# A change to a kernel

A Trainium2 kernel in raw Bass. Each change is traced through the code before it is run; then its result is given, and at the end why.

## The inputs

From the reference program:

~~~python
D_MODEL = 1024
BATCH = 1
SEQ = 256
DEPTH = 2
N_EVEN = (DEPTH + 1) // 2
N_ODD = DEPTH // 2
A_WIDTH = D_MODEL // 2
A_HEADS = 4
A_HEAD_DIM = A_WIDTH // A_HEADS
MLSTM_CHUNK = 128
CONV_WIDTH = 5
B_WIDTH = D_MODEL - A_WIDTH
B_GROUPS = 4
B_GROUP_DIM = B_WIDTH // B_GROUPS
SGU_CHUNK = 128
AB_IN = 4 * A_WIDTH + 4 * A_HEADS + 2 * B_WIDTH
C_HEADS = 16
C_NOPE = 64
C_ROPE = 32
C_V = 64
Q_LORA = 384
KV_LORA = 256
C_IN = Q_LORA + KV_LORA + C_ROPE
ROPE_BASE = 10000.0
Q_BLOCK = 128
D_FF = 4 * D_MODEL
EPS = 1e-6
DEPTH_2 = 1
N_HEADS = 16
HEAD_DIM = D_MODEL // N_HEADS
N_MIXERS = 2
CHUNK = 64
LEFT_CHUNKS = 8
BAND = (LEFT_CHUNKS + 1) * CHUNK
REL_CLIP = 128
N_REL = (CHUNK - 1) + REL_CLIP + 1
D_FF_2 = int(math.ceil(D_MODEL * 8 / 3 / 256) * 256)
N_A_LAYERS = (DEPTH_2 + N_MIXERS - 1) // N_MIXERS
RMS_EPS = 1e-6
_drawn_inputs = setup_inputs
def setup_inputs(seed=0):
    out = dict(first_inputs(seed))
    for name, value in second_inputs(seed + 1).items():
        if name != "x":
            out[name + "_2"] = value
    return out
def setup_inputs(seed=0):
    import zlib
    import numpy as np
    out = dict(_drawn_inputs(seed))
    spreads = {}
    factors = {'ab_norm': 2.903,
     'ab_head_g': 7.141,
     'ab_v_g': 7.022,
     'ab_bs': 7.614,
     'c_norm': 8.0,
     'c_q_g': 8.0,
     'c_kv_g': 8.0,
     'g_pre_mix_2': 3.263,
     'g_post_mix_2': 3.514,
     'g_pre_ffn_2': 3.67,
     'g_post_ffn_2': 4.847}
    for name, (base, spread) in spreads.items():
        noise = np.random.default_rng([zlib.crc32(name.encode()), seed]).standard_normal(out[name].shape)
        drawn = base * np.exp(spread * noise) if base else spread * noise
        out[name] = __import__('jax').numpy.asarray(drawn.astype(out[name].dtype))
    for name, factor in factors.items():
        out[name] = (out[name] * factor).astype(out[name].dtype)
    return out
~~~

## The kernel

This version passes the check below. Parts that the changes do not touch are left out, as marked.

~~~python
import math
from contextlib import ExitStack
import concourse.bass as bass
import numpy as np
from concourse import mybir
F32 = mybir.dt.float32
F32R = mybir.dt.float32r
I32 = mybir.dt.int32
ALU = mybir.AluOpType
ACT = mybir.ActivationFunctionType
AX = mybir.AxisListType
P = 128
D = 1024
KB = D // P
S = 256
TB = S // P
PIECE = 2048
RING = 3
EPS = 1e-6
NEG = -1.0e30
A_W, A_H, A_D, TAPS = 512, 4, 128, 5
PAD = (TAPS - 1) // 2
B_W, B_G = 512, 4
C_H, C_NOPE, C_ROPE, C_V = 16, 64, 32, 64
C_QK = C_NOPE + C_ROPE
HALF = C_ROPE // 2
Q_LORA, KV_LORA = 384, 256
C_IN = Q_LORA + KV_LORA + C_ROPE
CH = 256
D_FF = 4096
FC = D_FF // CH
H2, HD2, CHUNK = 16, 64, 64
REL_CLIP = 128
N_REL = CHUNK - 1 + REL_CLIP + 1
EXT = 384
D_FF2 = 2816
GC = D_FF2 // CH
P_QK, P_VA, P_VB, P_U, P_OA, P_AOUT = 0, 4, 6, 8, 10, 12
P_FFN0 = 16
P_CIN = P_FFN0 + 2 * FC
P_UQ = P_CIN + 3
P_UKV = P_UQ + 3
P_COUT = P_UKV + 2
P_FFN1 = P_COUT + 4
P_V2 = P_FFN1 + 2 * FC
P_QK2 = P_V2 + 4
P_O2 = P_QK2 + 8
P_GLU = P_O2 + 4
PIECES = P_GLU + 3 * GC
QK_ORDER = (0, 2, 1, 3)
T_AB, T_AMIX, T_FFN0, T_C, T_LAT, T_CMIX, T_FFN1, T_2, T_2MIX, T_GLU = range(10)
# ... lines 52 to 59 left out
JOBS = {}
# ... lines 61 to 65 left out
    JOBS[_name] = (sum(v[1] for v in JOBS.values()), _n, _w)
JOB_AT = {name: i for i, name in enumerate(JOBS)}
SS_ACT = ["ab0", "ab1", "ffn00", "ffn01", "c0", "c1", "cq0", "ckv0", "cq1", "ckv1", "ffn10", "ffn11", "fin0", "fin1",
          "pre0", "pre1", "pm0", "pm1", "glu0", "glu1", "pf0", "pf1"]
SQUARED = ("ffn00", "ffn01", "ffn10", "ffn11")
# ... lines 71 to 76 stand in the diff
PI_2 = float(np.float32(round((TWO_PI - PI_1) * 2 ** 20) / 2 ** 20))
PI_3 = TWO_PI - PI_1 - PI_2
ROUND = 1.5 * 2.0 ** 23
PI_IN = 3.1415925
def build(nc, d, out):
    ctx = ExitStack()
    with ctx:
        def sb(name, shape, dt=F32):
            return ctx.enter_context(nc.sbuf_tensor(name, shape, dt))
        def sem(name):
            return ctx.enter_context(nc.semaphore(name))
        psum = ctx.enter_context(nc.psum_tensor("psum", [P, 8, 512], F32))
        raw = sb("raw", [P, RING, PIECE])
        w_hi = sb("w_hi", [P, RING, PIECE], F32R)
        w_lo = sb("w_lo", [P, RING, PIECE], F32R)
        x = sb("x", [P, TB, D])
        xn = sb("xn", [P, TB, D])
# ... lines 94 to 98 left out
        g_hi = sb("g_hi", [P, 3, 2 * S], F32R)
        g_lo = sb("g_lo", [P, 3, 2 * S], F32R)
        ident = sb("ident", [P, P])
# ... lines 102 to 199 left out
        pm_row = c2(D)
        pf_row = c2(D)
# ... lines 202 to 207 left out
        piece_used = sem("piece_used")
# ... lines 209 to 225 left out
        dve_step = sem("dve_step")
# ... lines 227 to 231 left out
        ss_act = sem("ss_act")
        ss_dve = sem("ss_dve")
        rstd_ready = sem("rstd_ready")
        x_ready = sem("x_ready")
        xn_ready = sem("xn_ready")
# ... lines 237 to 243 stand in the diff
        gates_ready = sem("gates_ready")
        rows_turned = sem("rows_turned")
# ... lines 246 to 308 left out
        for first, c0 in ((P_VA, 1024), (P_OA, 1536), (P_U, w_uv0), (P_VB, w_uv0 + B_W)):
            for j in range(2):
                SRC[first + j] = cols_of(ab_w, 4 * j, 4 * j + 4, c0, c0 + 512)
        for first, w in ((P_AOUT, d["ab_w_out"][0]), (P_COUT, d["c_w_out"][0]), (P_O2, d["w_o_2"][0])):
# ... lines 313 to 315 left out
        for j, (k0, k1) in enumerate(((0, 3), (3, 6), (6, 8))):
# ... lines 317 to 327 left out
        def width(n):
            if n in SRC:
                return SRC[n].shape[1] * SRC[n].shape[2]
            return PIECE
# ... lines 332 to 351 left out
        def bank(b, n=1):
            return psum[:, b:b + n, :].rearrange("p b c -> p (b c)")
# ... lines 354 to 387 left out
        def _(sp):
# ... lines 389 to 395 left out
            def ffn(first, w1, w2):
                w1v = w1.rearrange("(k p) n -> p k n", p=P)
                w2v = w2.rearrange("(k p) n -> p k n", p=P)
                load(first, first % RING, w1v[:, :, 0:CH], a=KB)
                with sp.Fori(0, (FC - 1) // 3) as i:
                    for j in range(3):
                        n = first + 1 + 2 * j
                        load(n + 6 * i, n % RING, w1v[:, :, bass.ds((3 * i + j + 1) * CH, CH)], a=KB)
                        load(n + 1 + 6 * i, (n + 1) % RING, w2v[:, bass.ds((3 * i + j) * 2, 2), :], a=2)
                n = first + 2 * FC - 1
                load(n, n % RING, w2v[:, 2 * FC - 2:2 * FC, :], a=2)
            def glu(first):
# ... lines 408 to 448 left out
            for tb in range(TB):
                for half in range(2):
                    cs = slice(half * 512, (half + 1) * 512)
# ... lines 452 to 457 left out
            def step(ins):
                steps[0] += 1
                ins.then_inc(pool_step, 1)
                pool.wait_ge(pool_step, steps[0])
# ... lines 462 to 523 left out
        def _(act):
            steps = [0]
            def step(ins):
                steps[0] += 1
                ins.then_inc(act_step, 1)
                act.wait_ge(act_step, steps[0])
            def hi(n):
                if n >= PIECES:
                    return
                act.wait_ge(arrived[n % RING], 16 * (n // RING + 1))
                if n >= RING:
                    act.wait_ge(piece_used, n - RING + 1)
                for dst, src in zip(views(n, w_hi, False), views(n, raw, True)):
                    ins = act.activation(dst, src, ACT.Copy)
                ins.then_inc(hi_ready, 1)
            def hi_quarter(n, c):
                if c == 0:
                    act.wait_ge(arrived[n % RING], 16 * (n // RING + 1))
                    act.wait_ge(piece_used, n - RING + 1)
                cs = slice(c * PIECE // 4, (c + 1) * PIECE // 4)
# ... lines 544 to 546 left out
            def hi_loop(n0, i):
                slot = n0 % RING
                act.wait_ge(arrived[slot], 16 * (n0 // RING + 1) + 32 * i)
                act.wait_ge(piece_used, n0 - RING + 1 + 6 * i)
                act.activation(w_hi[:, slot, :], raw[:, slot, :], ACT.Copy).then_inc(hi_ready, 1)
            def turn(t, *part_of):
# ... lines 553 to 558 stand in the diff
                                             scale=1.0 if g is None else g)
                    ins.then_inc(h_hi_ready, 1)
            def mix_hi(t, q, pv, b):
                act.wait_ge(pv, 4 * q + 4)
                act.activation(mix_part(t, q, h_hi, g_hi), bank(b), ACT.Copy).then_inc(h_hi_ready, 1)
            sums = [0]
            def squares(src, c, scale=1.0):
                if sums[0]:
                    act.wait_ge(ss_act, sums[0])
# ... lines 568 to 576 stand in the diff
                act.activation(r_row[:, :], bank(b)[:, 0:S], ACT.Copy).then_inc(row_ready, 1)
            def rs(name, i=0):
                c = JOBS[name][0] + i
                return rstd[:, c:c + 1]
# ... lines 581 to 583 left out
            act.activation(cols[:, 0:KB], bank(0)[:, 0:KB], ACT.Copy).then_inc(cols_ready, 1)
            act.wait_ge(cols_ready, 1)
            for c in range(2):
                turn(T_AB, 2 * c, 2 * c + 2)
                act.wait_ge((first_half, arrived[0])[c], 16)
                cs = slice(c * PIECE // 2, (c + 1) * PIECE // 2)
                act.activation(w_hi[:, 0, cs], raw[:, 0, cs], ACT.Copy).then_inc((hi_half, hi_ready)[c], 1)
# ... lines 591 to 633 left out
            def decay_of(u):
# ... lines 635 to 637 left out
                at = back * A_H + h
# ... lines 639 to 647 left out
            act.wait_ge(piece_used, P_U + 2)
# ... lines 649 to 653 left out
            act.wait_ge(piece_used, P_OA + 2)
            for tb in range(TB):
                act.activation(oa[:, tb, :], bank(6 + tb), ACT.Sigmoid, scale=rs(f"ab{tb}")).then_inc(evac_oa, 1)
# ... lines 657 to 660 left out
            for j in range(1, 3):
                hi(P_AOUT + j + RING)
            act.wait_ge(trig_in, 1)
            act.activation(trig[:, :, :, :], ang2[:, :, :, :], ACT.Sin).then_inc(trig_ready, 1)
# ... lines 665 to 671 stand in the diff
                        act.wait_ge(g_lo_ready, hb + c - 2)
                    act.activation(g_act[:, r, :], bank(4 + r), ACT.Relu).then_inc(act_out, 1)
                    act.wait_ge(act_out, hb + c + 1)
                    act.activation(g_hi[:, r, :], g_act[:, r, :], ACT.Square).then_inc(g_hi_ready, 1)
                hidden(0, 0, first)
                hi(first + RING)
                def chunk(c, j, i):
                    n = first + 1 + 2 * j
                    hidden(c + 1, (j + 1) % 3, n + 6 * i)
                    if isinstance(i, int):
                        hi(n + 6 * i + RING)
                        hi(n + 6 * i + 1 + RING)
                    else:
                        hi_loop(n + RING, i)
                        hi_loop(n + 1 + RING, i)
                for j in range(3):
                    chunk(j, j, 0)
                with act.Fori(1, (FC - 1) // 3) as i:
                    for j in range(3):
                        chunk(3 * i + j, j, i)
# ... lines 692 to 698 stand in the diff
            for tb in range(TB):
                if tb == 0:
                    act.wait_ge(cin_half, 1)
                else:
                    act.wait_ge(piece_used, P_CIN + 3)
# ... lines 704 to 707 left out
            for j in range(3):
                act.wait_ge(piece_used, P_UQ + j + 1)
# ... lines 710 to 717 left out
            for j in range(2):
                act.wait_ge(piece_used, P_UKV + j + 1)
# ... lines 720 to 753 left out
            mix_hi(T_CMIX, 3, at_pv[0], 7)
            for j in range(3):
                hi(P_COUT + j + RING)
# ... lines 757 to 763 stand in the diff
            for n in range(2):
                act.wait_ge(piece_used, P_V2 + 2 * n + 2)
# ... lines 766 to 796 left out
            for p in range(6, H2 // 2 + 1):
# ... lines 798 to 801 left out
                    copy_pt(h)
# ... lines 803 to 818 stand in the diff
            row_out(2, 0)
            hb, first = 2 * FC, P_GLU
# ... lines 821 to 823 left out
            def glu_hi(c, r):
                act.wait_ge(mul_out, hb + c + 1)
                act.activation(g_hi[:, r, :], g_mul[:, r, :], ACT.Copy).then_inc(g_hi_ready, 1)
# ... lines 827 to 830 left out
            def glu_chunk(c, j, i):
                n = first + 2 + 3 * j
                silu_glu(c + 1, (j + 1) % 2)
                ahead = hi if isinstance(i, int) else hi_loop
                a = (lambda k: (n + 6 * i + k + RING,)) if isinstance(i, int) else (lambda k: (n + k + RING, i))
                ahead(*a(0))
                glu_hi(c + 1, (j + 1) % 2)
                ahead(*a(1))
                ahead(*a(2))
            for j in range(2):
                glu_chunk(j, j, 0)
            with act.Fori(1, (GC - 1) // 2 - 1) as i:
                for j in range(2):
                    glu_chunk(2 * i + j, j, i)
# ... lines 845 to 851 stand in the diff
            def step(ins):
                steps[0] += 1
                ins.then_inc(dve_step, 1)
                dve.wait_ge(dve_step, steps[0])
            def lo(n):
                if n >= PIECES:
                    return
                dve.wait_ge(hi_ready, n + 1)
                for dst, src, high in zip(views(n, w_lo, False), views(n, raw, True), views(n, w_hi, False)):
                    ins = dve.tensor_tensor(dst, src, high, ALU.subtract)
                ins.then_inc(lo_ready, 1)
# ... lines 863 to 869 stand in the diff
                    ins.then_inc(lo_ready, 1)
            def lo_loop(n0, i):
                slot = n0 % RING
                dve.wait_ge(hi_ready, n0 + 1 + 6 * i)
                dve.tensor_tensor(w_lo[:, slot, :], raw[:, slot, :], w_hi[:, slot, :], ALU.subtract)\
                    .then_inc(lo_ready, 1)
            def turn(t, *part_of):
                part_of = part_of or (None,)
                for at, q in list(enumerate(PAIRS[t]))[slice(*part_of)]:
                    dve.wait_ge(h_hi_ready, t_base(t) + at + 1)
                    for k in range(2 * q, min(2 * q + 2, T_BLOCKS[t])):
                        g = gain(t, k)
                        ins = dve.scalar_tensor_tensor(
                            out=h_lo[:, k, :], in0=bank(4 + q)[:, (k % 2) * S:(k % 2 + 1) * S],
                            scalar=1.0 if g is None else g, in1=h_hi[:, k, :], op0=ALU.mult, op1=ALU.subtract)
                    ins.then_inc(h_lo_ready, 1)
            def rs(name, i=0):
                c = JOBS[name][0] + i
# ... lines 888 to 907 stand in the diff
                        .then_inc(diag_ready, 1)
# ... lines 909 to 913 left out
            for c in range(2):
                turn(T_AB, 2 * c, 2 * c + 2)
                cs = slice(c * PIECE // 2, (c + 1) * PIECE // 2)
# ... lines 917 to 922 left out
            rs_wait("ab1")
# ... lines 924 to 1012 left out
            def unit_out(u):
# ... lines 1014 to 1016 left out
                at = back * A_H + h
# ... lines 1018 to 1064 left out
            c1 = JOBS["ha"][0]
# ... lines 1066 to 1070 left out
            for tb in range(TB):
                dve.tensor_tensor(xn[:, tb, 0:A_W], hsum[:, tb, :], oa[:, tb, :], ALU.mult).then_inc(xn_ready, 1)
# ... lines 1073 to 1076 left out
            n0 = S - N_REL
# ... lines 1078 to 1089 left out
            for c in (PI_1, PI_2, PI_3):
                step(dve.scalar_tensor_tensor(out=ang[:, :, :], in0=turns[:, :, :], scalar=-c, in1=ang[:, :, :],
                                              op0=ALU.mult, op1=ALU.add))
            step(dve.tensor_scalar(ang2[:, 1, :, :], ang[:, :, :], PI_IN, -PI_IN, ALU.min, ALU.max))
            step(dve.tensor_scalar(ang[:, :, :], ang[:, :, :], math.pi / 2, None, ALU.add))
# ... lines 1095 to 1105 stand in the diff
                    dve.tensor_tensor(g_mul[:, r, :], g_act[:, r, :], g_act[:, r, :], ALU.mult).then_inc(mul_out, 1)
                    dve.wait_ge(mul_out, hb + c + 1)
                    dve.wait_ge(g_hi_ready, hb + c + 1)
# ... lines 1109 to 1111 left out
                lo(first + RING)
                def chunk(c, j, i):
                    n = first + 1 + 2 * j
# ... lines 1115 to 1133 stand in the diff
                dve.tensor_tensor(t[0], first, cos, ALU.mult)
                dve.tensor_tensor(t[1], second, sin, ALU.mult)
# ... lines 1136 to 1140 left out
            for tb in range(TB):
                rs_wait(f"ckv{tb}")
# ... lines 1143 to 1155 left out
            dve.wait_ge(turned, turned_base(T_LAT) + 3)
            qv = q_tok[:, :, :].rearrange("p t (h e) -> p t h e", h=C_H)
            cs = [trig[:, i].unsqueeze(2).to_broadcast([P, TB, C_H, HALF]) for i in range(2)]
# ... lines 1159 to 1193 left out
            for i in range(C_H + 1):
# ... lines 1195 to 1199 left out
                if 7 <= i < 15:
                    lo_quarter(P_COUT + 1 + (i - 7) // 4, (i - 7) % 4)
# ... lines 1202 to 1212 stand in the diff
                rs_wait(f"fin{tb}")
                for half in range(2):
                    cs = slice(half * 512, (half + 1) * 512)
                    dve.scalar_tensor_tensor(out=x[:, tb, cs], in0=x[:, tb, cs], scalar=rs(f"fin{tb}"),
                                             in1=fin_row[:, cs], op0=ALU.mult, op1=ALU.mult).then_inc(x_ready, 1)
            rs_wait("pre1")
            c0, c1 = JOBS["fin0"][0], JOBS["pre0"][0]
# ... lines 1220 to 1238 left out
            for j in range(8):
# ... lines 1240 to 1242 left out
                dve.wait_ge(piece_used, P_QK2 + j + 1)
# ... lines 1244 to 1255 left out
            for p in range(6, H2 // 2):
                bias_max(2 * p)
                bias_max(2 * p + 1)
                normalise2(2 * p)
# ... lines 1260 to 1278 stand in the diff
            diagonal([rs("glu0"), rs("glu1")])
            hb, first = 2 * FC, P_GLU
            def glu_scale(c, r, n_gate):
                dve.wait_ge(piece_used, n_gate + 1)
# ... lines 1283 to 1285 left out
            def glu_mul(c, r, n_up):
                dve.wait_ge(act_out, hb + c + 1)
                dve.wait_ge(piece_used, n_up + 1)
                dve.tensor_tensor(g_mul[:, r, :], g_act[:, r, :], bank(5 + 2 * r), ALU.mult).then_inc(mul_out, 1)
            def glu_lo(c, r):
                dve.wait_ge(g_hi_ready, hb + c + 1)
                dve.tensor_tensor(g_lo[:, r, :], g_mul[:, r, :], g_hi[:, r, :], ALU.subtract).then_inc(g_lo_ready, 1)
# ... lines 1293 to 1298 left out
            def glu_chunk(c, j, i):
                n = first + 2 + 3 * j
                r = (j + 1) % 2
                ahead = lo if isinstance(i, int) else lo_loop
                a = (lambda k: (n + 6 * i + k + RING,)) if isinstance(i, int) else (lambda k: (n + k + RING, i))
                glu_scale(c + 1, r, n + 6 * i)
                ahead(*a(0))
                glu_mul(c + 1, r, n + 1 + 6 * i)
                glu_lo(c + 1, r)
                ahead(*a(1))
                ahead(*a(2))
            for j in range(2):
                glu_chunk(j, j, 0)
            with dve.Fori(1, (GC - 1) // 2 - 1) as i:
                for j in range(2):
                    glu_chunk(2 * i + j, j, i)
# ... lines 1315 to 1321 stand in the diff
                pe.matmul(dst, stat[0], mov[0], start=first, stop=False, skip_group_check=shared)
                pe.matmul(dst, stat[0], mov[1], start=False, stop=False, skip_group_check=shared)
                return pe.matmul(dst, stat[1], mov[0], start=False, stop=last, skip_group_check=shared)
            def h_block(k, tb=None, t=None):
                if tb is None:
                    return h_hi[:, k, :], h_lo[:, k, :]
                if t == T_2MIX:
                    at = (k % 2) * S + tb * P
                    return [mix_part(t, k // 2, a, b)[:, at:at + P] for a, b in ((h_hi, g_hi), (h_lo, g_lo))]
# ... lines 1331 to 1347 stand in the diff
                        pe.wait_ge(xn_ready, XN_AT[t] + count)
# ... lines 1349 to 1355 stand in the diff
                pe.wait_ge(h_lo_ready, t_base(t) + PAIRS[t].index(k // 2) + 1)
            def stationary_slice(slot, t, b, i, between=None, first_use=False):
                wh = w_hi[:, slot, :].rearrange("p (k c) -> p k c", k=KB)
                wl = w_lo[:, slot, :].rearrange("p (k c) -> p k c", k=KB)
                f = i // 2
                for k in range((i % 2) * KB // 2, (i % 2 + 1) * KB // 2):
                    if first_use and f == 0 and k % 2 == 0:
                        h_wait(t, k)
# ... lines 1364 to 1366 left out
                    if i == 3 and k == KB - 1:
                        ins.then_inc(piece_used, 1)
                    if between:
                        between(k)
# ... lines 1371 to 1376 stand in the diff
                wh, wl = part(w_hi, first + j, 4), part(w_lo, first + j, 4)
                tb = i // 2
                if t is not None and tb == 0:
                    h_wait(t, 4 * j + 2 * (i % 2))
                for k in (2 * (i % 2), 2 * (i % 2) + 1):
                    ins = product(bank(banks[tb]), h_block(4 * j + k, tb), (wh[:, k, :], wl[:, k, :]),
                                  j == 0 and k == 0, j == 1 and k == 3)
                if i == 3:
                    ins.then_inc(piece_used, 1)
            def moving(first, banks, t=None):
# ... lines 1387 to 1413 stand in the diff
                    ins = pe.matmul(bank(b)[:, tb * P:(tb + 1) * P], ones[:, :], diag[:, tb, :], start=True, stop=True)
# ... lines 1415 to 1420 left out
            pe.wait_ge(ident_ready, 1)
# ... lines 1422 to 1428 stand in the diff
            wl = w_lo[:, 0, :].rearrange("p (k c) -> p k c", k=KB)
            for g in range(2):
# ... lines 1431 to 1434 left out
                for f in range(2):
                    for k in range(4 * g, 4 * g + 4):
                        if f == 0 and k % 2 == 0:
                            h_wait(T_AB, k)
# ... lines 1439 to 1441 left out
            ins.then_inc(piece_used, 1)
# ... lines 1443 to 1463 left out
            for dq in range(4):
                for tb in range(TB):
                    at = dq * S + tb * P
# ... lines 1467 to 1473 left out
            for q, rows in enumerate((a_row, mt_row)):
                for tb in range(TB):
                    for back in range(2):
                        at = 16 * q + 8 * tb + A_H * back
# ... lines 1478 to 1539 left out
            turn(T_AMIX, parts=[(0, 4, 8, None), (1, 4, 8, None)])
            def turn_heads():
# ... lines 1542 to 1552 stand in the diff
                    split(n + 6 * i)
                    if not (isinstance(c, int) and c < 2):
                        pe.wait_ge(act_out, hb + c - 1)
# ... lines 1556 to 1565 stand in the diff
                    for j in range(3):
                        chunk(3 * i + j, j, i)
# ... lines 1568 to 1576 stand in the diff
                wh, wl = part(w_hi, n, k1 - k0), part(w_lo, n, k1 - k0)
                for tb in range(TB):
                    for k in range(k0, k1):
                        if tb == 0:
                            h_wait(T_C, k)
# ... lines 1582 to 1587 stand in the diff
            turn(T_LAT)
            for j in range(3):
                n = P_UQ + j
                split(n)
                wh, wl = part(w_hi, n, 3), part(w_lo, n, 3)
                for tb in range(TB):
                    for k in range(3):
                        if j == 0 and tb == 0:
                            h_wait(T_LAT, k)
                        ins = product(bank(2 * j + tb), h_block(k, tb), (wh[:, k, :], wl[:, k, :]), k == 0, k == 2)
                ins.then_inc(piece_used, 1)
# ... lines 1599 to 1604 left out
            h_wait(T_LAT, 4)
            pe.wait_ge(krT_ready, 1)
            for j in range(2):
                n = P_UKV + j
                split(n)
                wh, wl = part(w_hi, n, 2), part(w_lo, n, 2)
# ... lines 1611 to 1631 left out
            for n in range(8):
# ... lines 1633 to 1636 left out
                for i in range(2):
                    h = 2 * n + i
                    for tb in range(TB):
                        at = i * S + tb * P
# ... lines 1641 to 1655 left out
            def c_turn(h):
# ... lines 1657 to 1662 left out
                for kb in range(2):
                    for qb in range(2):
                        at = kb * S + qb * P
# ... lines 1666 to 1682 left out
            def pipeline(n, *stages):
                for i in range(n + len(stages) - 1):
                    for lag, stage in enumerate(stages):
# ... lines 1686 to 1695 stand in the diff
                moving_slice(P_V2 + 2, 0, (2, 3), i)
# ... lines 1697 to 1750 left out
                        end2(j - 2)
# ... lines 1752 to 1759 stand in the diff
                if not (isinstance(c, int) and c < 2):
                    pe.wait_ge(gate_scaled, c - 1)
                stationary(n0 % RING, T_GLU, 4 + 2 * r, isinstance(c, int) and c == 0)
                split(n0 + 1 + 6 * i)
                if isinstance(c, int) and c == 0:
                    stationary_slice((n0 + 1) % RING, T_GLU, 5, 0)
                    spread_row(2, 0)
                    for q in range(1, 4):
                        stationary_slice((n0 + 1) % RING, T_GLU, 5, q)
                    return
# ... lines 1770 to 1791 stand in the diff
        "g_post_ffn_2", "w_gate_2", "w_up_2", "w_down_2"]
# ... lines 1793 to 1807 left out
~~~

## The check

Each version is built for the chip and then run in the instruction-level simulator with its race detector on. The run must end, and the outputs must be finite and agree with the reference within bounds. A version can fail by a data race, a semaphore race, a deadlock, NaN or inf, wrong values, a read of memory that it has not written, or a refusal by the build. The simulator fills memory that was never written with NaN and refuses most reads of bytes that still belong to an earlier tile.

## Change 1, to the kernel above

~~~diff
--- before.py
+++ after.py
@@ -71,6 +71,7 @@
 SS_DVE = ["vb", "ha"]
 X_AT = {"ffn0": 0, "c": 4, "ffn1": 8, "fin": 12, "pre": 16, "glu": 20, "out": 24}
 XN_AT = {T_AMIX: 0, T_LAT: 2}
+ACC_AT = (0, 3, 6, 9, 12, 13)
 PAIRS = {t: (2, 3, 0, 1) if t == T_AMIX else tuple(range(T_BANKS[t])) for t in range(len(T_BANKS))}
 TWO_PI = 2 * math.pi
 PI_1 = 6.28125
@@ -237,7 +238,7 @@
         turned = sem("turned")
         h_hi_ready = sem("h_hi_ready")
         h_lo_ready = sem("h_lo_ready")
-        acc_half = sem("acc_half")
+        acc_part = sem("acc_part")
         gates_done = sem("gates_done")
         gate_abs = sem("gate_abs")
         gate_ln = sem("gate_ln")
@@ -553,6 +554,8 @@
                 part_of = part_of or (None,)
                 for at, q in list(enumerate(PAIRS[t]))[slice(*part_of)]:
                     act.wait_ge(turned, turned_base(t) + at + 1)
+                    if t == T_FFN0 and q == PAIRS[T_AMIX][3]:
+                        act.wait_ge(piece_used, P_AOUT + 4)
                     for k in range(2 * q, min(2 * q + 2, T_BLOCKS[t])):
                         g = gain(t, k)
                         ins = act.activation(h_hi[:, k, :], bank(4 + q)[:, (k % 2) * S:(k % 2 + 1) * S], ACT.Copy,
@@ -568,9 +571,9 @@
                 sums[0] += 1
                 act.activation(junk[:, 0:src.shape[-1]], src, ACT.Square, scale=scale,
                                accum_out=ssq[:, c:c + 1]).then_inc(ss_act, 1)
-            def squares_x(jobs, x_at):
+            def squares_x(jobs, x_at, done=(2, 4)):
                 for tb in range(TB):
-                    act.wait_ge(x_ready, x_at + 2 * tb + 2)
+                    act.wait_ge(x_ready, x_at + done[tb])
                     squares(x[:, tb, :], JOBS[jobs[tb]][0])
             def row_out(n, b):
                 act.wait_ge(row_spread, n + 1)
@@ -665,7 +668,7 @@
             def ffn(first, hb, t, jobs, x_at):
                 turn(t)
                 hi(first + RING - 1)
-                squares_x(jobs, x_at)
+                squares_x(jobs, x_at, (3, 4))
                 def hidden(c, r, n_w1):
                     act.wait_ge(piece_used, n_w1 + 1)
                     if not (isinstance(c, int) and c < 3):
@@ -692,7 +695,7 @@
             ffn(P_FFN0, 0, T_FFN0, ("ffn00", "ffn01"), X_AT["ffn0"])
             turn(T_C)
             hi(P_CIN + RING - 1)
-            squares_x(("c0", "c1"), X_AT["c"])
+            squares_x(("c0", "c1"), X_AT["c"], (3, 4))
             act.wait_ge(rstd_ready, JOB_AT["c1"] + 1)
             for j in range(2):
                 hi(P_CIN + j + RING)
@@ -757,7 +760,7 @@
             ffn(P_FFN1, FC, T_FFN1, ("ffn10", "ffn11"), X_AT["ffn1"])
             turn(T_2)
             hi(P_V2 + RING - 1)
-            squares_x(("fin0", "fin1"), X_AT["fin"])
+            squares_x(("fin0", "fin1"), X_AT["fin"], (3, 4))
             hi(P_V2 + RING)
             squares_x(("pre0", "pre1"), X_AT["pre"])
             row_out(1, 5)
@@ -803,16 +806,17 @@
                 if p == 7:
                     mix_hi(T_2MIX, 2, at_pv[1], OUT2[2])
             mix_hi(T_2MIX, 3, at_pv[1], OUT2[3])
-            for j in range(-1, 3):
+            for j in range(-1, 2):
                 hi(P_O2 + j + RING)
-            def squares_acc(stage, last, jobs, pre):
-                for tb in range(TB):
-                    if tb == 0:
-                        act.wait_ge(acc_half, stage + 1)
-                    else:
-                        act.wait_ge(piece_used, last + 1)
-                    squares(bank(2 * tb, 2), JOBS[jobs[tb]][0], pre[tb])
-            squares_acc(4, P_O2 + 3, ("pm0", "pm1"), (1.0, 1.0))
+            def squares_acc(stage, last, tb, job, pre):
+                if tb == 0:
+                    act.wait_ge(acc_part, ACC_AT[stage] + 1)
+                else:
+                    act.wait_ge(piece_used, last + 1)
+                squares(bank(2 * tb, 2), JOBS[job][0], pre)
+            squares_acc(4, P_O2 + 3, 0, "pm0", 1.0)
+            hi(P_GLU + 1)
+            squares_acc(4, P_O2 + 3, 1, "pm1", 1.0)
             turn(T_GLU)
             hi(P_GLU + RING - 1)
             squares_x(("glu0", "glu1"), X_AT["glu"])
@@ -845,7 +849,8 @@
             i = (GC - 1) // 2 - 1
             for j in range(2):
                 glu_chunk(2 * i + j, j, i)
-            squares_acc(5, PIECES - 1, ("pf0", "pf1"), (rs("glu0"), rs("glu1")))
+            for tb in range(TB):
+                squares_acc(5, PIECES - 1, tb, f"pf{tb}", rs(f"glu{tb}"))
         @block.vector
         def _(dve):
             steps = [0]
@@ -863,7 +868,7 @@
             def lo_quarter(n, c):
                 if c == 0:
                     dve.wait_ge(hi_ready, n + 1)
-                cs = slice(c * PIECE // 4, (c + 1) * PIECE // 4)
+                cs = slice(c * width(n) // 4, (c + 1) * width(n) // 4)
                 ins = dve.tensor_tensor(w_lo[:, n % RING, cs], raw[:, n % RING, cs], w_hi[:, n % RING, cs],
                                         ALU.subtract)
                 if c == 3:
@@ -888,20 +893,28 @@
                 return rstd[:, c:c + 1]
             def rs_wait(name):
                 dve.wait_ge(rstd_ready, JOB_AT[name] + 1)
-            def acc_wait(stage, last, tb):
-                if tb == 0:
-                    dve.wait_ge(acc_half, stage + 1)
+            def residual(stage, last, tb, half, jobs=None):
+                if jobs and half == 0:
+                    rs_wait(jobs[tb])
+                if tb == 1 and half == 1:
+                    dve.wait_ge(piece_used, last + 1)
                 else:
-                    dve.wait_ge(piece_used, last + 1)
-            def residual(stage, last, jobs=None):
-                for tb in range(TB):
-                    if jobs:
-                        rs_wait(jobs[tb])
-                    acc_wait(stage, last, tb)
-                    for half in range(2):
-                        xh = x[:, tb, half * 512:(half + 1) * 512]
-                        dve.scalar_tensor_tensor(out=xh, in0=bank(2 * tb + half), scalar=rs(jobs[tb]) if jobs else 1.0,
-                                                 in1=xh, op0=ALU.mult, op1=ALU.add).then_inc(x_ready, 1)
+                    dve.wait_ge(acc_part, ACC_AT[stage] + 2 * half + tb + 1)
+                xh = x[:, tb, half * 512:(half + 1) * 512]
+                dve.scalar_tensor_tensor(out=xh, in0=bank(2 * tb + half), scalar=rs(jobs[tb]) if jobs else 1.0,
+                                         in1=xh, op0=ALU.mult, op1=ALU.add).then_inc(x_ready, 1)
+            def seam(stage, last, t, jobs=None):
+                residual(stage, last, 0, 0, jobs)
+                lo_quarter(last + 2, 0)
+                residual(stage, last, 1, 0, jobs)
+                lo_quarter(last + 2, 1)
+                residual(stage, last, 0, 1, jobs)
+                turn(t, 0, 1)
+                residual(stage, last, 1, 1, jobs)
+                turn(t, 1, 2)
+                lo_quarter(last + 2, 2)
+                turn(t, 2, 4)
+                lo_quarter(last + 2, 3)
             def diagonal(cols_of_r):
                 for tb in range(TB):
                     dve.tensor_scalar(diag[:, tb, :], ident[:, :], cols_of_r[tb], None, ALU.mult)\
@@ -1095,11 +1108,9 @@
             step(dve.tensor_scalar(turns[:, :, :], ang[:, :, :], math.pi, -TWO_PI, ALU.is_gt, ALU.mult))
             step(dve.tensor_tensor(ang[:, :, :], ang[:, :, :], turns[:, :, :], ALU.add))
             dve.tensor_scalar(ang2[:, 0, :, :], ang[:, :, :], PI_IN, -PI_IN, ALU.min, ALU.max).then_inc(trig_in, 1)
-            for j in range(1, 3):
-                lo(P_AOUT + j + RING)
-            residual(0, P_AOUT + 3)
-            def ffn(first, hb, t, jobs, stage):
-                turn(t)
+            lo(P_FFN0)
+            seam(0, P_AOUT + 3, T_FFN0)
+            def ffn(first, hb, t_next, jobs, stage):
                 lo(first + RING - 1)
                 def hidden(c, r):
                     dve.wait_ge(act_out, hb + c + 1)
@@ -1115,19 +1126,22 @@
                     hidden(c + 1, (j + 1) % 3)
                     if isinstance(i, int):
                         lo(n + 6 * i + RING)
-                        lo(n + 6 * i + 1 + RING)
+                        if n + 6 * i + 1 + RING < first + 2 * FC + 1:
+                            lo(n + 6 * i + 1 + RING)
                     else:
                         lo_loop(n + RING, i)
                         lo_loop(n + 1 + RING, i)
+                rounds = (FC - 1) // 3
                 for j in range(3):
                     chunk(j, j, 0)
-                with dve.Fori(1, (FC - 1) // 3) as i:
+                with dve.Fori(1, rounds - 1) as i:
                     for j in range(3):
                         chunk(3 * i + j, j, i)
-                residual(stage, first + 2 * FC - 1, jobs)
-            ffn(P_FFN0, 0, T_FFN0, ("ffn00", "ffn01"), 1)
+                for j in range(3):
+                    chunk(3 * (rounds - 1) + j, j, rounds - 1)
+                seam(stage, first + 2 * FC - 1, t_next, jobs)
+            ffn(P_FFN0, 0, T_C, ("ffn00", "ffn01"), 1)
             dve.memset(krr[:, :, 0:C_NOPE], 0.0).then_inc(krr_zero, 1)
-            turn(T_C)
             for j in range(-1, 2):
                 lo(P_CIN + j + RING)
             def rope(first, second, out_lo, out_hi, cos, sin, t):
@@ -1202,11 +1216,10 @@
                 if i % 4 == 0 and i >= 8:
                     mix_lo(T_CMIX, (i - 8) // 4, 4 + (i - 8) // 4)
             mix_lo(T_CMIX, 3, 7)
-            for j in range(3):
+            for j in range(2):
                 lo(P_COUT + j + RING)
-            residual(2, P_COUT + 3)
-            ffn(P_FFN1, FC, T_FFN1, ("ffn10", "ffn11"), 3)
-            turn(T_2)
+            seam(2, P_COUT + 3, T_FFN1)
+            ffn(P_FFN1, FC, T_2, ("ffn10", "ffn11"), 3)
             lo(P_V2 + RING - 1)
             dve.wait_ge(rows2_loaded, 48)
             for tb in range(TB):
@@ -1260,19 +1273,23 @@
                 normalise2(2 * p + 1)
             mix_lo(T_2MIX, 2, OUT2[2])
             mix_lo(T_2MIX, 3, OUT2[3])
-            for j in range(-1, 3):
+            for j in range(-1, 2):
                 lo(P_O2 + j + RING)
-            def post_norm(jobs, pre, row):
-                for tb in range(TB):
-                    dve.wait_ge(ss_act, SS_ACT.index(jobs[tb]) + 1)
-                    step(dve.scalar_tensor_tensor(out=xn[:, tb, :], in0=bank(2 * tb, 2), scalar=pre[tb],
-                                                  in1=row, op0=ALU.mult, op1=ALU.mult))
-                    rs_wait(jobs[tb])
-                    for half in range(2):
-                        cs = slice(half * 512, (half + 1) * 512)
-                        dve.scalar_tensor_tensor(out=x[:, tb, cs], in0=xn[:, tb, cs], scalar=rs(jobs[tb]),
-                                                 in1=x[:, tb, cs], op0=ALU.mult, op1=ALU.add).then_inc(x_ready, 1)
-            post_norm(("pm0", "pm1"), (1.0, 1.0), pm_row)
+            def post_norm(stage, last, tb, job, pre, row):
+                if tb == 0:
+                    dve.wait_ge(acc_part, ACC_AT[stage] + 1)
+                else:
+                    dve.wait_ge(piece_used, last + 1)
+                step(dve.scalar_tensor_tensor(out=xn[:, tb, :], in0=bank(2 * tb, 2), scalar=pre,
+                                              in1=row, op0=ALU.mult, op1=ALU.mult))
+                rs_wait(job)
+                for half in range(2):
+                    cs = slice(half * 512, (half + 1) * 512)
+                    dve.scalar_tensor_tensor(out=x[:, tb, cs], in0=xn[:, tb, cs], scalar=rs(job),
+                                             in1=x[:, tb, cs], op0=ALU.mult, op1=ALU.add).then_inc(x_ready, 1)
+            post_norm(4, P_O2 + 3, 0, "pm0", 1.0, pm_row)
+            lo(P_GLU + 1)
+            post_norm(4, P_O2 + 3, 1, "pm1", 1.0, pm_row)
             turn(T_GLU)
             lo(P_GLU + RING - 1)
             rs_wait("glu1")
@@ -1315,7 +1332,8 @@
             i = (GC - 1) // 2 - 1
             for j in range(2):
                 glu_chunk(2 * i + j, j, i)
-            post_norm(("pf0", "pf1"), (rs("glu0"), rs("glu1")), pf_row)
+            for tb in range(TB):
+                post_norm(5, PIECES - 1, tb, f"pf{tb}", rs(f"glu{tb}"), pf_row)
         @block.tensor
         def _(pe):
             def product(dst, stat, mov, first, last, shared=False):
@@ -1331,17 +1349,23 @@
                 return h_hi[:, k, tb * P:(tb + 1) * P], h_lo[:, k, tb * P:(tb + 1) * P]
             def split(n):
                 pe.wait_ge(lo_ready, n + 1)
-            def turn(t, x_at=None, parts=None):
+            def turn_x(x_at, tb, g, count):
+                pe.wait_ge(x_ready, x_at + count)
+                for k in range(4 * g, 4 * g + 4):
+                    at = (k % 2) * S + tb * P
+                    ins = pe.transpose(bank(4 + k // 2)[:, at:at + P], x[:, tb, k * P:(k + 1) * P], ident[:, :])
+                    if tb == TB - 1 and k % 2:
+                        ins.then_inc(turned, 1)
+            def turn_late(x_at):
+                turn_x(x_at, 0, 1, 3)
+                turn_x(x_at, 1, 1, 4)
+            def turn(t, parts=None):
                 n = T_BLOCKS[t]
-                if x_at is not None:
-                    parts = [(tb, 4 * g, 4 * g + 4, 2 * tb + g + 1) for tb in range(TB) for g in range(2)]
-                elif parts is None:
+                if parts is None:
                     parts = [(tb, 0, n, tb + 1) for tb in range(TB)]
                 for tb, k0, k1, count in parts:
                     if t == T_AB:
                         pe.wait_ge(x_loaded[tb], 16)
-                    elif x_at is not None:
-                        pe.wait_ge(x_ready, x_at + count)
                     elif count is None:
                         pe.wait_ge(sgu_read, 2)
                     else:
@@ -1349,7 +1373,7 @@
                     for k in range(k0, k1):
                         at = (k % 2) * S + tb * P
                         ins = pe.transpose(bank(4 + k // 2)[:, at:at + P],
-                                           (x if x_at is not None else xn)[:, tb, k * P:(k + 1) * P], ident[:, :])
+                                           (x if t == T_AB else xn)[:, tb, k * P:(k + 1) * P], ident[:, :])
                         if tb == TB - 1 and (k % 2 or k == n - 1):
                             ins.then_inc(turned, 1)
             def h_wait(t, k):
@@ -1371,6 +1395,19 @@
             def stationary(slot, t, b, first_use=False):
                 for i in range(4):
                     stationary_slice(slot, t, b, i, first_use=first_use)
+            def stationary_seam(slot, t, b, x_at):
+                wh = w_hi[:, slot, :].rearrange("p (k c) -> p k c", k=KB)
+                wl = w_lo[:, slot, :].rearrange("p (k c) -> p k c", k=KB)
+                for q in range(KB // 2):
+                    h_wait(t, 2 * q)
+                    for f in range(2):
+                        for k in (2 * q, 2 * q + 1):
+                            ins = product(bank(b)[:, f * S:(f + 1) * S],
+                                          (wh[:, k, f * P:(f + 1) * P], wl[:, k, f * P:(f + 1) * P]),
+                                          h_block(k), k == 0 and f == 0, k == KB - 1, True)
+                    if q == 0:
+                        turn_late(x_at)
+                ins.then_inc(piece_used, 1)
             def moving_slice(first, j, banks, i, t=None):
                 if i == 0:
                     split(first + j)
@@ -1387,27 +1424,47 @@
                 for j in range(2):
                     for i in range(4):
                         moving_slice(first, j, banks, i, t)
-            def out_piece(act_of, n_slot, first, last, between=None):
+            def out_cols(act_of, n_slot, tb, h, first, last):
                 wh = w_hi[:, n_slot, :].rearrange("p (k c) -> p k c", k=2)
                 wl = w_lo[:, n_slot, :].rearrange("p (k c) -> p k c", k=2)
+                for k in range(2):
+                    ins = product(bank(2 * tb + h), act_of(k, tb),
+                                  (wh[:, k, h * 512:(h + 1) * 512], wl[:, k, h * 512:(h + 1) * 512]),
+                                  first and k == 0, last and k == 1)
+                return ins
+            def out_block(act_of, n_slot, tb, first, last):
+                for h in range(2):
+                    ins = out_cols(act_of, n_slot, tb, h, first, last)
+                return ins
+            def out_piece(act_of, n_slot, first, between=None):
                 for tb in range(TB):
-                    for k in range(2):
-                        for h in range(2):
-                            ins = product(bank(2 * tb + h), act_of(k, tb),
-                                          (wh[:, k, h * 512:(h + 1) * 512], wl[:, k, h * 512:(h + 1) * 512]),
-                                          first and k == 0, last and k == 1)
-                    if last and tb == 0:
-                        ins.then_inc(acc_half, 1)
+                    ins = out_block(act_of, n_slot, tb, first, False)
                     if between and tb == 0:
                         between()
                 ins.then_inc(piece_used, 1)
-            def out_product(first, t, js=range(4), between=None):
+            def out_seam(act_of, n_slot, x_at):
+                for tb in range(TB):
+                    out_cols(act_of, n_slot, tb, 0, False, True).then_inc(acc_part, 1)
+                turn_x(x_at, 0, 0, 1)
+                out_cols(act_of, n_slot, 0, 1, False, True).then_inc(acc_part, 1)
+                turn_x(x_at, 1, 0, 2)
+                out_cols(act_of, n_slot, 1, 1, False, True).then_inc(piece_used, 1)
+            def out_last_two(act_before, slot_before, act_of, n_slot, ready):
+                out_block(act_before, slot_before, 0, False, False)
+                ready()
+                out_block(act_of, n_slot, 0, False, True).then_inc(acc_part, 1)
+                out_block(act_before, slot_before, 1, False, False).then_inc(piece_used, 1)
+                out_block(act_of, n_slot, 1, False, True).then_inc(piece_used, 1)
+            def mixed(t, j):
+                k0 = 2 * PAIRS[t][j]
+                return lambda k, tb: h_block(k0 + k, tb, t)
+            def mixed_wait(first, t, j):
+                split(first + j)
+                h_wait(t, 2 * PAIRS[t][j])
+            def out_product(first, t, js, between=None):
                 for j in js:
-                    k0 = 2 * PAIRS[t][j]
-                    split(first + j)
-                    h_wait(t, k0)
-                    out_piece(lambda k, tb: h_block(k0 + k, tb, t), (first + j) % RING, j == 0, j == 3,
-                              between if j == js[-1] else None)
+                    mixed_wait(first, t, j)
+                    out_piece(mixed(t, j), (first + j) % RING, j == 0, between if j == js[-1] else None)
             def spread_row(n, b):
                 pe.wait_ge(diag_ready, 2 * n + 2)
                 for tb in range(TB):
@@ -1422,7 +1479,7 @@
             pe.wait_ge(norm_loaded, 16)
             pe.transpose(bank(0)[:, 0:KB], vecs[0:KB, :], ident[0:KB, 0:KB]).then_inc(vecs_turned, 1)
             warm(3)
-            turn(T_AB, 0)
+            turn(T_AB)
             warm(8)
             pe.wait_ge(cols_ready, 1)
             wh = w_hi[:, 0, :].rearrange("p (k c) -> p k c", k=KB)
@@ -1542,11 +1599,12 @@
                 pe.wait_ge(unit_done, 2 * A_H)
                 turn(T_AMIX, parts=[(0, 0, 4, 1), (1, 0, 4, 2)])
             out_product(P_AOUT, T_AMIX, range(2), turn_heads)
-            out_product(P_AOUT, T_AMIX, range(2, 4))
-            def ffn(first, hb, t, x_at):
-                turn(t, x_at)
+            out_product(P_AOUT, T_AMIX, range(2, 3))
+            mixed_wait(P_AOUT, T_AMIX, 3)
+            out_seam(mixed(T_AMIX, 3), (P_AOUT + 3) % RING, X_AT["ffn0"])
+            def ffn(first, hb, t, x_at, x_next):
                 split(first)
-                stationary(first % RING, t, 4, True)
+                stationary_seam(first % RING, t, 4, x_at)
                 def chunk(c, j, i):
                     n = first + 1 + 2 * j
                     r1 = (j + 1) % 3
@@ -1556,10 +1614,10 @@
                     stationary(n % RING, t, 4 + r1)
                     split(n + 1 + 6 * i)
                     pe.wait_ge(g_lo_ready, hb + c + 1)
-                    down(j % 3, (n + 1) % RING, isinstance(c, int) and c == 0, False)
-                def down(r, slot, start, stop):
-                    out_piece(lambda k, tb: (g_hi[:, r, k * S + tb * P:k * S + (tb + 1) * P],
-                                             g_lo[:, r, k * S + tb * P:k * S + (tb + 1) * P]), slot, start, stop)
+                    out_piece(hidden_of(j % 3), (n + 1) % RING, isinstance(c, int) and c == 0)
+                def hidden_of(r):
+                    return lambda k, tb: (g_hi[:, r, k * S + tb * P:k * S + (tb + 1) * P],
+                                          g_lo[:, r, k * S + tb * P:k * S + (tb + 1) * P])
                 for j in range(3):
                     chunk(j, j, 0)
                 with pe.Fori(1, (FC - 1) // 3) as i:
@@ -1568,9 +1626,8 @@
                 n = first + 2 * FC - 1
                 split(n)
                 pe.wait_ge(g_lo_ready, hb + FC)
-                down((FC - 1) % 3, n % RING, False, True)
-            ffn(P_FFN0, 0, T_FFN0, X_AT["ffn0"])
-            turn(T_C, X_AT["c"])
+                out_seam(hidden_of((FC - 1) % 3), n % RING, x_next)
+            ffn(P_FFN0, 0, T_FFN0, X_AT["ffn0"], X_AT["c"])
             for j, (k0, k1) in enumerate(((0, 3), (3, 6), (6, 8))):
                 n = P_CIN + j
                 split(n)
@@ -1582,6 +1639,8 @@
                         for c0, c1 in ((0, 512), (512, C_IN)):
                             ins = product(bank(2 * tb, 2)[:, c0:c1], h_block(k, tb),
                                           (wh[:, k - k0, c0:c1], wl[:, k - k0, c0:c1]), k == 0, k == KB - 1)
+                    if j == 0 and tb == 0:
+                        turn_late(X_AT["c"])
                     if j == 2 and tb == 0:
                         ins.then_inc(cin_half, 1)
                 ins.then_inc(piece_used, 1)
@@ -1686,10 +1745,16 @@
                         if stage and 0 <= i - lag < n:
                             stage(i - lag)
             pipeline(C_H, c_scores, None, c_turn, c_pv)
-            out_product(P_COUT, T_CMIX)
-            ffn(P_FFN1, FC, T_FFN1, X_AT["ffn1"])
-            turn(T_2, X_AT["fin"])
-            moving(P_V2, (0, 1), T_2)
+            out_product(P_COUT, T_CMIX, range(3))
+            mixed_wait(P_COUT, T_CMIX, 3)
+            out_seam(mixed(T_CMIX, 3), (P_COUT + 3) % RING, X_AT["ffn1"])
+            ffn(P_FFN1, FC, T_FFN1, X_AT["ffn1"], X_AT["fin"])
+            for i in range(4):
+                moving_slice(P_V2, 0, (0, 1), i, T_2)
+                if i == 1:
+                    turn_late(X_AT["fin"])
+            for i in range(4):
+                moving_slice(P_V2, 1, (0, 1), i, T_2)
             moving_slice(P_V2 + 2, 0, (2, 3), 0)
             spread_row(1, 5)
             for i in range(1, 4):
@@ -1752,8 +1817,13 @@
             for p in range(6, H2 // 2 + 2):
                 begin2(p)
                 end2(p)
-            out_product(P_O2, T_2MIX)
-            turn(T_GLU, X_AT["glu"])
+            out_product(P_O2, T_2MIX, range(2))
+            mixed_wait(P_O2, T_2MIX, 2)
+            out_last_two(mixed(T_2MIX, 2), (P_O2 + 2) % RING, mixed(T_2MIX, 3), (P_O2 + 3) % RING,
+                         lambda: mixed_wait(P_O2, T_2MIX, 3))
+            for tb in range(TB):
+                for g in range(2):
+                    turn_x(X_AT["glu"], tb, g, 2 * tb + g + 1)
             hb, first = 2 * FC, P_GLU
             def gate_up(c, r, n0, i):
                 split(n0 + 6 * i)
@@ -1770,22 +1840,29 @@
                 if not (isinstance(c, int) and c < 2):
                     pe.wait_ge(mul_out, hb + c - 1)
                 stationary((n0 + 1) % RING, T_GLU, 5 + 2 * r)
-            def glu_down(c, r, n0, i, start, stop):
-                split(n0 + 6 * i)
+            def glu_of(r):
+                return lambda k, tb: (g_hi[:, r, k * S + tb * P:k * S + (tb + 1) * P],
+                                      g_lo[:, r, k * S + tb * P:k * S + (tb + 1) * P])
+            def glu_wait(c, n):
+                split(n)
                 pe.wait_ge(g_lo_ready, hb + c + 1)
-                out_piece(lambda k, tb: (g_hi[:, r, k * S + tb * P:k * S + (tb + 1) * P],
-                                         g_lo[:, r, k * S + tb * P:k * S + (tb + 1) * P]), n0 % RING, start, stop)
             gate_up(0, 0, first, 0)
             def glu_chunk(c, j, i):
                 n = first + 2 + 3 * j
                 gate_up(c + 1, (j + 1) % 2, n, i)
-                glu_down(c, j % 2, n + 2, i, isinstance(c, int) and c == 0, False)
+                glu_wait(c, n + 2 + 6 * i)
+                out_piece(glu_of(j % 2), (n + 2) % RING, isinstance(c, int) and c == 0)
             for j in range(2):
                 glu_chunk(j, j, 0)
-            with pe.Fori(1, (GC - 1) // 2) as i:
+            with pe.Fori(1, (GC - 1) // 2 - 1) as i:
                 for j in range(2):
                     glu_chunk(2 * i + j, j, i)
-            glu_down(GC - 1, (GC - 1) % 2, PIECES - 1, 0, False, True)
+            i = (GC - 1) // 2 - 1
+            glu_chunk(2 * i, 0, i)
+            gate_up(GC - 1, 0, first + 5, i)
+            glu_wait(GC - 2, PIECES - 2)
+            out_last_two(glu_of(1), (PIECES - 2) % RING, glu_of(0), (PIECES - 1) % RING,
+                         lambda: glu_wait(GC - 1, PIECES - 1))
 _INS = ["x", "positions", "ab_norm", "ab_w_in", "ab_conv", "ab_gate_b", "ab_head_g", "ab_v_g", "ab_ws", "ab_bs",
         "ab_w_out", "c_norm", "c_w_in", "c_q_g", "c_kv_g", "c_w_uq", "c_w_ukv", "c_w_out", "ffn_norm", "ffn_w1",
         "ffn_w2", "final_norm", "g_pre_mix_2", "g_post_mix_2", "w_qkv_2", "w_o_2", "rel_bias_2", "g_pre_ffn_2",
~~~

### Trace

1. Hunks in order.
- `ACC_AT = (0, 3, 6, 9, 12, 13)` added; semaphore `acc_half` becomes `acc_part`.
- ACT `turn`: extra wait on `piece_used >= P_AOUT + 4` before writing one pair of `h_hi` in T_FFN0.
- `squares_x` gains `done`; (3, 4) for ffn0, c, ffn1, fin; `x_ready`, `x`.
- ACT `hi(P_O2 + j + RING)` loses j = 2; `hi(P_GLU + 1)` moves between the two `squares_acc` calls, now per tb; banks 0-1, 2-3.
- DVE `lo_quarter` slices by `width(n)`.
- DVE `residual` per (tb, half); new `seam` mixes residual, `lo_quarter(last + 2, ·)` and `turn`; banks 0-7.
- DVE `ffn` peels the last round and skips one `lo`; `lo` loops at P_AOUT, P_COUT, P_O2 shortened.
- DVE `post_norm`: the wait on `ss_act` is replaced by waits on `acc_part` / `piece_used`; banks 0-1, 2-3, `xn`.
- PE: `turn_x`, `turn_late`, `stationary_seam`, `out_seam`, `out_last_two`; banks 0-7; `turned`, `x_ready`, `acc_part`, `piece_used`; GLU loop peeled.

2. `acc_part` counts. Each `out_seam` gives three increments: (tb0,h0), (tb1,h0), (tb0,h1). Four seams reach 12; each `out_last_two` gives one, so 13 and 14. `residual` waits `ACC_AT + 2*half + tb + 1`: (0,0) needs +1, (1,0) +2, (0,1) +3, and (1,1) waits `piece_used >= last + 1`. Stage 4 waits 13, stage 5 waits 14. All increments ride on matmuls, which the Trainium skill (PSUM — Partial Sum Buffer) states start and complete in program order. The counts agree.

3. `x_ready` order. The DVE order is now (0,0), (1,0), (0,1), (1,1). `turn_x` is called with counts 1 for (tb0,g0), 2 for (tb1,g0), 3 for (tb0,g1), 4 for (tb1,g1); g covers columns 512g to 512g+511, which is `half`. `squares_x` with (3, 4): tb0 is whole at 3, tb1 at 4. The "pre" and "glu" stages keep the tb-major order with (2, 4) and `2*tb + g + 1`. Each count names the right write.

4. Can the seam lock up? Stage 0, last = 15. PE: two `out_cols`, waits `x_ready` 1, `out_cols`, waits `x_ready` 2, `out_cols` with `piece_used` to 16. DVE `lo_quarter(17, 0)` waits `hi_ready >= 18`; `hi(17)` waits `piece_used >= 15`, given by piece 14 before the seam. `turned` rises twice in `turn_x(x_at, 1, 0, 2)` (k = 1, 3). ACT turns pairs 0 and 1, DVE follows with `turn(t, 0, 1)`, then residual (1,1), `turn(t, 1, 2)`. PE in `stationary_seam` needs `split(16)`, given by `lo(P_FFN0)` ahead of the seam, then `h_wait(t, 0)`, then `turn_late` needs `x_ready` 3 and 4, both issued by DVE without needing later PE work. `turned` then rises twice more and `turn(t, 2, 4)` proceeds. No cycle forms.

5. `h_hi` overwrite during the last piece. For T_AMIX, `PAIRS[3] = 1`: piece 15 reads blocks 2, 3 until `piece_used` is 16, and ACT's new wait for q = 1 holds exactly that. DVE's `h_lo` write follows `h_hi_ready`. For T_CMIX the last piece reads pair 3, blocks 6, 7, rewritten only after `turn_late`, which sits behind the seam's matmuls. Where `mix_part` places those blocks is left out. The FFN seams read `g_hi`, `g_lo` only.

6. `stationary_seam` writes bank 4 while transposes fill banks 4-7. At q = 0 `h_wait(t, 0)` means DVE, and before it ACT, finished reading bank 4. `turn_late` writes banks 6, 7 only. Two groups share bank 4, with `start` only at k = 0, f = 0; f = 1 uses columns 256-511, finds the bits cleared and overwrites at k = 0. That is the first idiom for shared banks, with disjoint columns. Transposes to banks 6, 7 clear only those banks' bits.

7. `lo_ready` sequence. Before seam 0: `lo(16)`; seam gives 17; `lo(18)`, `lo(19)`, chunks onward. FFN0 last round, i = 4, j = 2: n + 24 = 45, `lo(48)`, and 49 < 49 is false, so 49 comes from `seam(1, 47)`; then `lo(50)`, `lo(51)`. PE needs `split(48)` after `out_seam`, already given. P_CIN = 48, P_UQ = 51, P_UKV = 54, P_COUT = 56, P_FFN1 = 60: `lo(59)`, `lo(60)`, seam gives 61. The sequence has no gap. Piece 49 holds three k blocks; `lo_quarter` covers `width(49)` contiguously in the slot, and whether that matches `views` is in lines left out.

8. P_V2 = 92, P_QK2 = 96, P_O2 = 104, P_GLU = 108, GC = 11, PIECES = 141. `hi(106..108)`, then `hi(109)` waits `piece_used >= 107`, given by the third block of `out_last_two`, which needs only `split(107)` and the mix. `piece_used` order 106, 107 is kept. GLU tail: i = 4, `gate_up(10, 0, 113, 4)` uses pieces 137, 138; pieces 139, 140 go to `out_last_two`, slots 1 and 2. The old loop used r = 1 for c = 9 and r = 0 for c = 10, as here.

9. The removed wait in `post_norm`. Before:
`dve.wait_ge(ss_act, SS_ACT.index(jobs[tb]) + 1)` held the read `in0=bank(2 * tb, 2)` until ACT's `squares(bank(2 * tb, 2), ...)` completed. Now, for tb = 0, stage 4:
- ACT: `act.wait_ge(acc_part, 13)`, then Square reading `bank(0, 2)`, 128 partitions by 1024 columns.
- DVE: `dve.wait_ge(acc_part, 13)`, then `scalar_tensor_tensor` reading `bank(0, 2)`.
Does anything else order the two? `rs_wait(job)` comes after the `step(...)` that reads the banks. ACT's only further wait is `ss_act >= sums[0]`, its own earlier sum. DVE's preceding instruction is `lo(108)`, waiting on `hi(108)`, which precedes ACT's Square. So one increment releases both engines onto banks 0 and 1, all four quadrants.

10. Both accesses are reads, so is that harmless? The Trainium skill (PSUM — Partial Sum Buffer) states that two engines on the same bank and quadrant at once raise `PSUM_COLLISION`, a ScalarE read against a VectorE read included, with wrong data for the readers. The pair in step 9 is such a conflict. For tb = 1, ACT runs `hi(109)` then waits `piece_used >= 108` and reads banks 2-3; DVE's `lo(109)` waits only on `hi(109)`, then the same `piece_used` value releases its read of banks 2-3. Stage 5 repeats this with `acc_part >= 14` and `piece_used >= 141`. Four unordered pairs result.

11. Remaining places. In `turn`, DVE reads bank 4+q after `h_hi_ready`, so ACT is finished with it. P_CIN matmuls into banks 0-1 follow `h_wait(T_C, 0)`, after residual (0,1) on DVE; banks 2-3 follow `turn_late`, which waits `x_ready` +4. In P_V2, tb = 0 writes bank 0 after `h_wait`, and bank 1 is written after `turn_late` at i = 1. These close.

12. Weighing. Counts, ring order and accumulation flags hold in steps 2-8 and 11. The one fault found is the missing order between ACT's Square and DVE's read of banks 0-1 at stage 4, absent on every schedule and met first there, ahead of the three later pairs. The forecast is a reported PSUM bank conflict; a pass would need the detector to accept two unordered reads of one bank.

Verdict before the run: it fails with a data race (chance of passing: 14 in 100).

### Result

The version failed with a data race.

~~~text
PsumBankConflict: PSUM bank conflict (core 0): Activation READ(psum) and the earlier DVE READ(psum) both use PSUM bank 0, partitions 0-31, and nothing orders them: the earlier instruction is DVE instruction #643 and engine Activation is only synchronized with DVE instructions through #641.
Prior Instruction I-2639 : DVE TensorScalarPtr wait:S[acc_part]>=13 out=[dt.float32@xn_set:[[2048, 128], [1, 1024]]] in=[dt.float32@psum_set:[[4096, 128], [1, 1024]], 1, dt.float32@arena_set+13664:[[16640, 128], [1, 1024]]] op0=AluOpType.mult reverse0=False op1=AluOpType.mult reverse1=False apply_transpose=False is_tensor_scalar_addr=False is_scalar_tensor_tensor=True is_tensor_tensor_scan=False negate_second_output=False  update:S[dve_step]++1
Current Instruction I-1357 : ACT Activation wait:S[ss_act]>=16 out=[dt.float32@junk_set:[[1024, 128], [1, 1024]], dt.float32@ssq_set+32:[[38, 128], [1, 1]]] in=[dt.float32@psum_set:[[4096, 128], [1, 1024]], 0, 1, 0] func=ActivationFunctionType.Square  update:S[ss_act]++1
~~~

## Trying a fix

Step 9 found this fault. In the message DVE's `scalar_tensor_tensor` waits `acc_part` >= 13, ACT's Square waits `ss_act` >= 16, and both read bank 0, partitions 0-31. `post_norm` must again wait for the Square's own increment: 17 for pm0, 18 for pm1, 21 and 22 for pf0 and pf1.

~~~diff
--- before.py
+++ after.py
@@ -1281,4 +1281,5 @@
                 else:
                     dve.wait_ge(piece_used, last + 1)
+                dve.wait_ge(ss_act, SS_ACT.index(job) + 1)
                 step(dve.scalar_tensor_tensor(out=xn[:, tb, :], in0=bank(2 * tb, 2), scalar=pre,
                                               in1=row, op0=ALU.mult, op1=ALU.mult))
~~~

The one wait serves all four calls, so each DVE read of banks 0-1 or 2-3 follows ACT's Square on them. No cycle appears: the Square needs only PE's `acc_part` or `piece_used` and ACT's earlier work, and `hi(P_GLU + 1)` needs `piece_used` 107, which PE gives without new DVE work. The `acc_part` and `piece_used` waits stay and change no count. The remaining risk is a second fault in the GLU tail, which the first run did not reach. Chance of passing: 85 in 100.

The patched version passed the check.

The run confirms that the restored order ends the report and that no deadlock or second fault follows in the simulator; the patched version was not run on a chip. The patch cures the fault. It gives up only the overlap of ACT's Square with DVE's scaling of the same banks. The `acc_part` and `piece_used` waits in `post_norm` are now redundant, since the Square already waits for the same counts.

## Why change 1 failed

The deciding rule comes from the Trainium skill (PSUM — Partial Sum Buffer): two engines must not use one bank and quadrant at once, reads against reads included. Before the change, the `ss_act` wait in `post_norm` kept these two reads apart. A chip would be harmed too: by that page, overlapping reads raise `PSUM_COLLISION` and mostly return wrong data.

The trace in hindsight. Steps 9 and 10 decided it, and both hold. Step 12's doubt is settled: the detector rejects two unordered reads of one bank. Steps 5 and 7 rested on left-out lines (`mix_part`, `views`); the patched version keeps those lines and passes, which clears them in the simulator only. The three later pairs of step 10 were not run to a report. The patched version does not have them, since the added wait covers all four jobs.

To carry over. When a wait before a PSUM read is moved from another reader's semaphore to the matmul's semaphore, list every engine that reads that bank. ScalarE and VectorE reads of one bank and quadrant need an order between them, as a write would.
